# A change to a kernel

A Trainium2 kernel in Tile. Each change is traced through the code before it is run; then its result is given, and at the end why.

## The inputs

From the reference program:

~~~python
D_MODEL = 1024
BATCH = 1
SEQ = 1024
DEPTH = 1
DEC_BATCH = 8
DEC_SEQ = 1
PAST_LEN = 2048
PAGE_SIZE = 128
HEAD_DIM = 64
HEADS_PER_GROUP = 4
GROUPS = ((128, 1), (512, 4), (2048, 16))
N_GROUPS = len(GROUPS)
N_HEADS = HEADS_PER_GROUP * N_GROUPS
ATTN_WIDTH = N_HEADS * HEAD_DIM
ATTN_OUT_WIDTH = HEADS_PER_GROUP * HEAD_DIM
ROT_DIM = HEAD_DIM // 4
ROPE_THETA = 500000.0
C_CONV = D_MODEL
CONV_WIDTH = 31
D_FF = 2816
FFN_CONV_WIDTH = 3
EPS = 1e-6
NEG = -1e30
IN_WIDTH = 2 * C_CONV + 3 * ATTN_WIDTH + 2 * D_MODEL
SPLITS = (C_CONV, 2 * C_CONV, 2 * C_CONV + ATTN_WIDTH, 2 * C_CONV + 2 * ATTN_WIDTH,
          2 * C_CONV + 3 * ATTN_WIDTH, 2 * C_CONV + 3 * ATTN_WIDTH + D_MODEL)
kernel_name = 'hybrid_conformer_conv_dilated_swa_convffn_step'
_drawn_inputs = setup_inputs
def setup_inputs(seed: int = 0) -> dict:
    key = jax.random.key(seed)
    ks = iter(jax.random.split(key, 32))
    def nrm(shape, scale):
        return scale * jax.random.normal(next(ks), shape, jnp.float32)
    L = DEPTH
    w0, w1, w2 = GROUPS[0][0], GROUPS[1][0], GROUPS[2][0]
    kvs = lambda w: (L, DEC_BATCH, min(w, PAST_LEN), HEADS_PER_GROUP, HEAD_DIM)
    return {
        'x_prompt': nrm((BATCH, SEQ, D_MODEL), 1.0),
        'x_sample': nrm((DEC_BATCH, DEC_SEQ, D_MODEL), 1.0),
        'state_conv': nrm((L, DEC_BATCH, CONV_WIDTH - 1, C_CONV), 0.5),
        'cache_k_w128': nrm(kvs(w0), 1.0),
        'cache_v_w128': nrm(kvs(w0), 1.0),
        'cache_k_w512': nrm(kvs(w1), 1.0),
        'cache_v_w512': nrm(kvs(w1), 1.0),
        'cache_k_w2048': nrm(kvs(w2), 1.0),
        'cache_v_w2048': nrm(kvs(w2), 1.0),
        'state_ffn_conv': nrm((L, DEC_BATCH, FFN_CONV_WIDTH - 1, 2 * D_FF), 1.0),
        'g_mix': 1.0 + nrm((L, D_MODEL), 0.05),
        'w_in': nrm((L, D_MODEL, IN_WIDTH), D_MODEL ** -0.5),
        'w_dw': nrm((L, CONV_WIDTH, C_CONV), CONV_WIDTH ** -0.5),
        'b_dw': nrm((L, C_CONV), 0.02),
        'ln_g': 1.0 + nrm((L, C_CONV), 0.05),
        'ln_b': nrm((L, C_CONV), 0.02),
        'w_conv_out': nrm((L, C_CONV, D_MODEL), C_CONV ** -0.5),
        'w_attn_out': nrm((L, ATTN_OUT_WIDTH, D_MODEL), ATTN_OUT_WIDTH ** -0.5),
        'w_out': nrm((L, D_MODEL, D_MODEL), D_MODEL ** -0.5),
        'g_ffn': 1.0 + nrm((L, D_MODEL), 0.05),
        'w_up': nrm((L, D_MODEL, 2 * D_FF), D_MODEL ** -0.5),
        'w_fdw': nrm((L, FFN_CONV_WIDTH, 2 * D_FF), FFN_CONV_WIDTH ** -0.5),
        'b_fdw': nrm((L, 2 * D_FF), 0.02),
        'w_down': nrm((L, D_FF, D_MODEL), D_FF ** -0.5),
        'g_final': 1.0 + nrm((D_MODEL,), 0.05),
    }
def setup_inputs(seed=0):
    import zlib
    import numpy as np
    out = dict(_drawn_inputs(seed))
    spreads = {}
    factors = {'b_dw': 4.141, 'ln_g': 2.758, 'ln_b': 8.0, 'b_fdw': 4.031}
    for name, (base, spread) in spreads.items():
        noise = np.random.default_rng([zlib.crc32(name.encode()), seed]).standard_normal(out[name].shape)
        drawn = base * np.exp(spread * noise) if base else spread * noise
        out[name] = __import__('jax').numpy.asarray(drawn.astype(out[name].dtype))
    for name, factor in factors.items():
        out[name] = (out[name] * factor).astype(out[name].dtype)
    return out
~~~

## The kernel

This version passes the check below. Parts that the changes do not touch are left out, as marked.

~~~python
from collections import deque
from contextlib import ExitStack
import numpy as np
import concourse.bass as bass
import concourse.tile as tile
from concourse import mybir
from concourse._compat import with_exitstack
F32 = mybir.dt.float32
F32R = mybir.dt.float32r
AF = mybir.ActivationFunctionType
ALU = mybir.AluOpType
AX = mybir.AxisListType
P = 128
DM = 1024
SEQ = 1024
NS = 8
T = SEQ + NS
NC3 = 3
CW = T // NC3
KB = DM // P
DFF = 2816
NPAIR = DFF // P
EPS = 1e-6
NEG = -1e30
DILS = (1, 4, 16)
WINS = (128, 512, 2048)
SLOT = 1056
NSLOT = 32
WB = 3
PSA = {"mm": 4, "s": 1, "t": 1, "o": 1}
PSB = {"mm": 6, "s": 1, "t": 1}
ZB = 4
EARLY = 300
GAPS = (4, 3, 2)
LAG = 1
PACE = 3
POOLK = (0, 1, 2, 3)
TURNS = ((0, 0, 0, 1, 1, 1), (2, 2, 2, 2, 2, 3))
RATES = (2.6, 2)
R5 = 2.5
RA = (2.5, 2.5, 3, 3)
OMAJOR = 2
B_RATE = 1
FIN = ((0, 440), (440, 776), (776, T))
HALF = 64
OW = 2 * HALF + 4
CHUNKS = ((0, 2), (2, 6), (6, 12), (12, 18), (18, 22))
HT = T // 2
SUB = HT // 2
PLAIN = 2
class Queue:
    def __init__(self, engine, tie):
        self.engine, self.tie, self.held, self.last = engine, tie, False, None
    def __getattr__(self, name):
        op = getattr(self.engine, name)
        def issue(*args, **kwargs):
            ins = op(*args, **kwargs)
            if self.held:
                self.tie(self.last, ins)
                self.last = ins
            return ins
        return issue
@with_exitstack
def trunk_step(ctx: ExitStack, tc: tile.TileContext, A: dict):
    nc = tc.nc
    PS = bass.MemoryType.PSUM
    DR = bass.MemoryType.DRAM
    const = ctx.enter_context(tc.tile_pool(name="const", bufs=1))
    wp = ctx.enter_context(tc.tile_pool(name="wp", bufs=2))
    blk = ctx.enter_context(tc.tile_pool(name="blk", bufs=NSLOT))
    small = ctx.enter_context(tc.tile_pool(name="small", bufs=2))
    dram = ctx.enter_context(tc.tile_pool(name="dram", bufs=1, space=DR))
    psb = [tc.alloc_tile_pool(name="psa", bufs=1, space=PS)]
    ph = [tc.alloc_tile_pool(name="ph0", bufs=2)]
    def scratch(name, tag, w=4 * P):
        return ph[0].tile([P, w], F32, tag=tag, name=name)
    def slot(name, dt=F32, w=T):
        return blk.tile([P, SLOT], dt, tag="blk", name=name)[:, :w]
    psn = [PSA]
    def bank(name, tag="mm"):
        return psb[0].tile([P, 512], F32, tag=tag, name=name, bufs=psn[0][tag])
    def two_banks(name):
        return psb[0].tile([P, 2, 512], F32, tag="s", name=name, bufs=1)
    def wide(name):
        return psb[0].tile([P, NC3, 512], F32, tag="wide", name=name, bufs=2)
    def half_wide(name):
        return psb[0].tile([P, 512], F32, tag="wide", name=name, bufs=2)
    def v3(ap):
        return ap.rearrange("p (a b) -> p a b", a=NC3)
    later, second, third, taps = deque(), deque(), deque(), deque()
    def advance(queue):
        while queue:
            if callable(queue[0]):
                queue.popleft()()
                return
            try:
                next(queue[0])
                return
            except StopIteration:
                queue.popleft()
    def pump():
        advance(later)
        for _ in range(B_RATE):
            advance(second)
        advance(third)
        rate[1] += rate[0]
        while rate[1] >= 1:
            advance(taps)
            rate[1] -= 1
    rate = [0, 0]
    def drain():
        while later or second or third or taps:
            pump()
    def cs(c):
        return slice(c * CW, (c + 1) * CW)
    def load_const(name, shape):
        t = const.tile(list(shape), F32, name=f"c_{name}")
        nc.sync.dma_start(t, A[name])
        return t
# ... lines 120 to 122 left out
    anchor, last_tap = [None], [None]
    def after(first, then):
        if first is not None:
            tc.add_manual_dep(
                then.ins, first.ins.name,
                mybir.DependencyInfo(mybir.DependencyClass.NoSync, mybir.DependencyReason.DATA),
                reason="order",
            )
    def ready(first, then):
        tc.add_manual_dep(
            then.ins, first.ins.name,
            mybir.DependencyInfo(mybir.DependencyClass.Sync, mybir.DependencyReason.DATA),
            reason="together",
        )
    act, dve = Queue(nc.scalar, after), Queue(nc.vector, after)
    def hold(on):
        act.held = dve.held = on
        act.last = dve.last = None
    def fetch_w(src, name):
        n = src.shape[-1]
        raw = wp.tile([P, 1024], F32, tag="raw", name=f"raw_{name}")[:, :n]
        return raw, nc.sync.dma_start(raw, src)
    def w_tiles(name):
        return [wp.tile([P, 1024], F32R, tag=n, name=f"{n}_{name}", bufs=WB) for n in ("hi", "lo")]
    def split_w(raw, name, extra=False):
        if extra:
            hi, lo = (slot(f"{n}_{name}", F32R, 1024) for n in ("hi", "lo"))
        else:
            hi, lo = (t[:, :raw.shape[-1]] for t in w_tiles(name))
        with tc.high_priority(EARLY):
            act.activation(hi, raw, AF.Copy)
            dve.tensor_tensor(out=lo, in0=raw, in1=hi.bitcast(F32), op=ALU.subtract)
        return hi, lo
    def load_by_dma(src, name):
        raw, d = fetch_w(src, name)
        hi, lo = w_tiles(name)
        with tc.high_priority(EARLY):
            act.activation(hi, raw, AF.Copy)
            act.activation(lo, raw, AF.Copy, scale=-1.0)
            nc.gpsimd.dma_start(lo, src, accum_op=ALU.add)
        paced(d)
        return hi, lo
    def load_w(src, name, extra=False):
        raw, d = fetch_w(src, name)
        w = split_w(raw, name, extra)
        paced(d)
        return w
    def paced(d):
        n_weights[0] += 1
        if n_weights[0] % pace[0] == 0 and cache_jobs:
            dst, s = cache_jobs.pop(0)
            after(d, nc.sync.dma_start(dst, s))
    def product(ps, w, off, xh, xl, c, ks=None, late=False, behind=None):
        n = len(xh)
        sl = cs(c) if isinstance(c, int) else c
# ... lines 178 to 188 left out
    def mm_blocks(jobs, xh, xl):
        for c in range(NC3):
            for w, off, name, evac in jobs:
                ps = bank(f"{name}_{c}")
                product(ps, w, off, xh, xl, c)
                evac(c, ps[:, :CW])
                pump()
    def mm_wide(jobs, xh, xl, order):
        tiles = [wide(name) for _, _, name, _ in jobs]
        for j, c in order:
            w, off, _, evac = jobs[j]
            product(tiles[j][:, c, :], w, off, xh, xl, c)
            if c == NC3 - 1:
                evac(tiles[j][:, :, :CW])
    ONE = ((0, 0), (0, 1), (0, 2))
    def split(src, hi, lo):
        act.activation(hi, src, AF.Copy)
        dve.tensor_tensor(out=lo, in0=src, in1=hi.bitcast(F32), op=ALU.subtract)
    mean_col = const.tile([P, 1], F32, name="mean_col")
    nc.vector.memset(mean_col, 1.0 / DM)
    eps_col = const.tile([P, 1], F32, name="eps_col")
    nc.vector.memset(eps_col, EPS)
    onesm = const.tile([P, P], F32, name="onesm")
    nc.vector.memset(onesm, 1.0)
    TOFF = (0, 128, 216)
    ALL = (0, 1, 2)
    def offsets(n):
        return [*range(0, n - P + 1, P)] + [n - P] * (n % P > 0)
    def token_mean(s_tile, starts, name):
        ps = bank(f"tm_{name}", "t")
        for j, o in enumerate(starts):
            nc.tensor.matmul(ps[:, j:j + 1], s_tile[:, o:o + P], mean_col, start=True, stop=True)
        return ps[:, :len(starts)]
    def group_starts(*groups):
        return [c * CW + off for c in groups for off in TOFF]
    def rsqrt(ps, tmp):
        y, r, u = tmp
        act.activation(y, ps, AF.Sqrt, bias=eps_col)
        dve.reciprocal(r, y)
        dve.scalar_tensor_tensor(u, r, -0.5, r, ALU.mult, ALU.mult)
        dve.scalar_tensor_tensor(y, ps, EPS, u, ALU.add, ALU.mult)
        dve.scalar_tensor_tensor(r, y, 1.5, r, ALU.add, ALU.mult)
        return r
    def token_rstd(ps, name):
        t = small.tile([P, 3, 9], F32, tag="rs", name=f"rs_{name}")
        return rsqrt(ps, [t[:, i, :ps.shape[-1]] for i in range(3)])
    def spread(r, name, behind=None, n=CW, d=None, tag="s"):
        offs = offsets(n)
        m = len(offs)
        d = (scratch(f"diag_{name}", "sm", m * P) if d is None else d).rearrange("p (a b) -> p a b", a=m)
        dve.tensor_tensor(
            out=d,
            in0=ident.unsqueeze(1).broadcast_to([P, m, P]),
            in1=r.unsqueeze(2).broadcast_to([P, m, P]),
            op=ALU.mult,
        )
        ps = bank(f"sp_{name}", tag)
        for j, off in enumerate(offs):
            after(behind, nc.tensor.matmul(ps[:, off:off + P], onesm, d[:, j, :], start=True, stop=True))
        return ps[:, :n]
    def add_square(s, x, sl, first, name):
        n = sl.stop - sl.start
        if first:
            nc.scalar.activation(s[:, sl], x[:, sl], AF.Square)
            return
        if n == CW:
            q = scratch(f"sq_{name}", "pr", CW)
        else:
            q = scratch(f"sq_{name}", "ca", T)
        nc.scalar.activation(q, x[:, sl], AF.Square)
        nc.vector.tensor_tensor(out=s[:, sl], in0=s[:, sl], in1=q, op=ALU.add)
    def rms_rows(blocks, c, rps, gi, outs_h, outs_l, name, ks=range(KB)):
        ts = {}
        for i, k in enumerate((*ks, None)):
            if k is not None:
                ts[k] = scratch(f"nrm_{name}{k}{c}", "pk", CW)
                dve.scalar_tensor_tensor(ts[k], blocks[k][:, cs(c)], pv[:, gi, k:k + 1], rps, ALU.mult, ALU.mult)
            if i:
                split(ts[ks[i - 1]], outs_h[ks[i - 1]][:, cs(c)], outs_l[ks[i - 1]][:, cs(c)])
# ... lines 268 to 270 left out
    def load_x(c, ks=range(KB)):
        for k in ks:
            nc.sync.dma_start(xs[k][:, cs(c)], x_in[k][:, cs(c)])
    pv = load_const("pvec", [P, 7, KB])
    warm = const.tile([P, 1], F32, name="warm")
    nc.scalar.activation(warm, mean_col, AF.Sqrt)
    G_MIX, G_FFN, G_FIN, B_DW, LN_G, LN_B = range(6)
# ... lines 278 to 280 left out
    def load_rows(c):
        for off in TOFF:
            name = f"xrow{c}{off}"
            x_rows.append(scratch(name, "cu", T)[:, :DM] if len(x_rows) in (4, 5) else slot(name, F32, DM))
            nc.sync.dma_start(x_rows[-1], A["x_rows"][c * CW + off:c * CW + off + P])
    def load_first(o, name):
        first_w.append(fetch_w(w_in[o], name)[0])
    raw0 = scratch("raw_ag0", "ca", T)[:, :1024]
    PARTS = (slice(0, 2 * P), slice(2 * P, KB * P))
    nc.sync.dma_start(raw0[:, PARTS[0]], w_in[8][:, PARTS[0]])
    load_x(0, (0,))
    nc.sync.dma_start(raw0[:, PARTS[1]], w_in[8][:, PARTS[1]])
    load_x(0, range(1, KB))
    ident = load_const("ident", [P, P])
# ... lines 295 to 299 left out
    x_sum = small.tile([P, 9], F32, tag="mu", name="x_sum")
    def scaled_split(c, ks=range(KB), g=G_MIX):
        for k in ks:
            xk = xs[k][:, cs(c)]
            act.activation(hh[k][:, cs(c)], xk, AF.Copy, scale=pv[:, g, k:k + 1])
            dve.scalar_tensor_tensor(hl[k][:, cs(c)], xk, pv[:, g, k:k + 1], hh[k][:, cs(c)].bitcast(F32),
                                     ALU.mult, ALU.subtract)
# ... lines 307 to 309 left out
    def first_products(blocks, c):
        for i in blocks:
            pss[c, i] = bank(f"first{i}{c}")
            end[c] = product(pss[c, i], ws[i], 0, hh, hl, c, late=c == i == 0)
    def first_rows(c):
        for i in range(3 * c, 3 * c + 3):
            sq = scratch(f"sq_n1{i}", "ca", T)
            act.activation(sq[:, :DM], x_rows[i], AF.Square, scale=DM ** -0.5, accum_out=x_sum[:, i:i + 1])
        ps = spread(token_rstd(x_sum[:, 3 * c:3 * c + 3], f"n1{c}"), f"n1{c}", end[c])
        return lambda: act.activation(rows1[:, cs(c)], ps, AF.Copy)
    def first_evac(blocks, c):
        for i in blocks:
            dve.tensor_tensor(out=first_out[i][:, cs(c)], in0=pss[c, i][:, :CW], in1=rows1[:, cs(c)], op=ALU.mult)
    def rescale(c):
        rms_rows(xs, c, rows1[:, cs(c)], G_MIX, hh, hl, "n1")
    R1, R2 = (0, 1, 2), (3, 4)
    hold(True)
    hi0 = wp.tile([P, 1024], F32R, tag="hi", name="hi_ag0", bufs=WB)
    lo0 = wp.tile([P, 1024], F32R, tag="lo", name="lo_ag0", bufs=WB)
# ... lines 329 to 356 left out
    anchor[0] = dve.tensor_tensor(out=first_out[1], in0=first_out[1], in1=first_out[0], op=ALU.mult)
# ... lines 358 to 369 left out
    hsum = const.tile([P, KB, NS], F32, name="hsum")
    def history():
        for i in range(2):
            t = slot(f"hist{i}", F32, 960).rearrange("p (k b t) -> p k b t", k=4, b=NS)
            nc.sync.dma_start(t, A["conv_hist"][:, i * 960:(i + 1) * 960].rearrange("p (k b t) -> p k b t", k=4, b=NS))
            yield
            for k in range(4):
                nc.vector.tensor_tensor(out=t[:, k], in0=t[:, k],
                                        in1=wdw[:, 4 * i + k, 0:30].unsqueeze(1).broadcast_to([P, NS, 30]), op=ALU.mult)
                if k % 2:
                    yield
            nc.vector.tensor_reduce(out=hsum[:, 4 * i:4 * i + 4, :], in_=t, op=ALU.add, axis=AX.X)
            yield
    def rows_copy(dst, src, b0, b1, lead, part=(0, 1)):
        s = src[b0:b1, lead:].rearrange("b (p f) -> p b f", p=P)
        d = dst[b0:b1].rearrange("b (p f) -> p b f", p=P)
        n = s.shape[-1] // part[1]
        f = slice(part[0] * n, (part[0] + 1) * n)
        return d[:, :, f], s[:, :, f]
# ... lines 389 to 396 left out
    u_dram = [dram.tile([P, T], F32, name=f"u_dram{k}") for k in range(KB)]
    c_sum = scratch("c_sum", "ln", T)
    c_dram = [dram.tile([P, T], F32, name=f"c_dram{k}") for k in range(KB)]
    def in_jobs(*jobs, load=load_by_dma):
        mm_blocks([(load(w_in[o], name), 0, name, ev) for o, name, ev in jobs], hh, hl)
    def glu(j, sg=None, u=None):
        sg = sg or slot(f"sg{j}")
        u = u or slot(f"u{j}")
        def ev_gate(c, ps):
            nc.scalar.activation(sg[:, cs(c)], ps, AF.Sigmoid)
        def ev_lin(c, ps):
            anchor[0] = nc.vector.tensor_tensor(out=u[:, cs(c)], in0=ps, in1=sg[:, cs(c)], op=ALU.mult)
        def store():
            nc.gpsimd.dma_start(u_dram[j], u)
            nc.gpsimd.dma_start(A["o_u"][j], u[:, SEQ - 30:T])
        return ev_gate, ev_lin, store
    def conv_wide(j):
        w = wdw[:, j, :]
        u = scratch(f"cu{j}", "cu", T)
        nc.gpsimd.dma_start(u, u_dram[j])
        acc = scratch(f"ca{j}", "ca", T)
        nc.gpsimd.tensor_scalar(acc[:, :SEQ], u[:, :SEQ], w[:, 30:31], pv[:, B_DW, j:j + 1], ALU.mult, ALU.add)
        yield
        for d in range(1, 31):
            tap = nc.vector.scalar_tensor_tensor(
                acc[:, d:SEQ], u[:, :SEQ - d], w[:, 30 - d:31 - d], acc[:, d:SEQ], ALU.mult, ALU.add)
            after(anchor[0], tap)
            yield
        r = small.tile([P, NS], F32, tag="hr", name=f"hr{j}")
        last_tap[0] = tap
        after(tap, nc.vector.scalar_tensor_tensor(r, u[:, SEQ:T], w[:, 30:31], hsum[:, j, :], ALU.mult, ALU.add))
        nc.vector.tensor_scalar(acc[:, SEQ:T], r, pv[:, B_DW, j:j + 1], None, ALU.add)
        if j == 0:
            nc.scalar.activation(c_sum, acc, AF.Copy)
        else:
            nc.vector.tensor_tensor(out=c_sum, in0=c_sum, in1=acc, op=ALU.add)
        nc.gpsimd.dma_start(c_dram[j], acc)
    glus = [glu(0, *first_out[:2]), glu(1, *first_out[2:4]), glu(2, first_out[4])]
    for j in range(KB):
        if j > 2:
            glus.append(glu(j))
            in_jobs((8 + j, f"ag{j}", glus[j][0]))
        if j > 1:
            in_jobs((j, f"al{j}", glus[j][1]))
        if j == 0:
            taps.append(history())
            rate[0] = RATES[0]
        glus[j][2]()
        taps.append(conv_wide(j))
        if j == 2:
            rope_c, rope_s = slot("rope_c"), slot("rope_s")
            nc.sync.dma_start(rope_c, A["rope"][0])
            nc.sync.dma_start(rope_s, A["rope"][1])
    def perm(ap, g):
        return ap[:, :SEQ].rearrange("p (m r) -> p r m", r=DILS[g])
    def major(ap, g):
        return ap[:, :SEQ].rearrange("p (r m) -> p r m", r=DILS[g])
    def rope(t, g, name):
        p = slot(f"{name}p")
        nc.vector.stream_shuffle(p, t, [i ^ 8 for i in range(32)])
        nc.vector.tensor_tensor(out=t, in0=t, in1=rope_c, op=ALU.mult)
        nc.vector.tensor_tensor(out=p, in0=p, in1=rope_s, op=ALU.mult)
        if g == 0:
            nc.vector.tensor_tensor(out=t, in0=t, in1=p, op=ALU.add)
            return t
        r = slot(f"{name}r")
        nc.vector.tensor_tensor(out=major(r, g), in0=perm(t, g), in1=perm(p, g), op=ALU.add)
        nc.vector.tensor_tensor(out=r[:, SEQ:T], in0=t[:, SEQ:T], in1=p[:, SEQ:T], op=ALU.add)
        return r
    def copy_to(t, scale):
        def ev(c, ps):
            nc.scalar.activation(t[:, cs(c)], ps, AF.Copy, scale=scale)
        return ev
    o_dram = [[dram.tile([SEQ, OW], F32, name=f"o_dram{g}{p}") for p in range(2)] for g in range(3)]
    ss_dram = [dram.tile([2 * NS, 3, P + 1], F32, name=f"ss_dram{p}") for p in range(2)]
    pp_dram = [dram.tile([2, 3, NS, P + 1], F32, name=f"pp_dram{p}") for p in range(2)]
    v_own = const.tile([P, 6, NS], F32, name="v_own")
    def write_kv(t, g, p, kv):
        if g == 0:
            nc.gpsimd.dma_start(A[f"o_{kv}p128"][p], t[:, SEQ - P:SEQ])
        elif g == 1:
            nc.gpsimd.dma_start(A[f"o_{kv}p512"][p], t[:, :SEQ].rearrange("p (r m) -> p r m", r=4)[:, :, P:])
        else:
            nc.gpsimd.dma_start(A[f"o_{kv}p2048"][p], t[:, :SEQ])
        nc.gpsimd.dma_start(A[f"o_{kv}new"][2 * g + p], t[:, SEQ:T])
    def attention_unit(g, p):
# ... lines 483 to 490 left out
        if g:
# ... lines 492 to 494 left out
            vt = vr
        nc.vector.tensor_copy(v_own[:, b, :], vt[:, SEQ:T])
        write_kv(vt, g, p, "v")
        v = slot(f"vk{b}", F32, SEQ).rearrange("p (i c) -> p i c", c=P)
        ot = slot(f"ot{b}", F32, 8 * OW).rearrange("p (i c) -> p i c", c=OW)
        def values():
            ps = two_banks(f"vtr{b}")
            for i in range(8):
                nc.tensor.transpose(ps[:, i // 4, i % 4 * P:(i % 4 + 1) * P], vt[:, i * P:(i + 1) * P], ident)
            nc.scalar.activation(v, ps.rearrange("p h (i c) -> p (h i) c", c=P), AF.Copy)
        def keys(i):
            prev = (g == 0 and i > 0) or (g == 1 and i % 2 == 1)
            return (2 * P if prev else P), ((i - 1) * P if prev else i * P), prev
        probs, turned, exps = {}, {}, {}
        def scores(i, run, extra):
            nk, k0, prev = keys(i)
            mask = mask_d if g == 2 else (mask_b if prev else mask_b[:, P:])
            sm = scratch(f"sm{b}{i}", "sm").rearrange("p (h k) -> p h k", h=2)
            mx = ot[:, i, 2 * HALF:2 * HALF + 2]
            den = ot[:, i, 2 * HALF + 2:2 * HALF + 4]
            sps = two_banks(f"s{b}{i}")
            for h in range(2):
                hs = slice(h * HALF, (h + 1) * HALF)
                after(run[0], nc.tensor.matmul(sps[:, h, :nk], q[hs, i * P:(i + 1) * P], k[hs, k0:k0 + nk],
                                               start=True, stop=True))
            for products in extra:
                products(sps[:2 * NS, 0, 2 * P:3 * P + 1])
            extra.clear()
            for h in range(2):
                nc.vector.tensor_tensor_reduce(
                    out=sm[:, h, :nk], in0=sps[:, h, :nk], in1=mask, scale=1.0, scalar=-3e38,
                    op0=ALU.add, op1=ALU.max, accum_out=mx[:, h:h + 1])
            nm = small.tile([P, 2], F32, tag="nm", name=f"nm{b}{i}")
            anchor[0] = free[0] = nc.vector.tensor_scalar(nm, mx, -1.0, None, ALU.mult)
            probs[i] = scratch(f"pr{b}{i}", "pr").rearrange("p (h k) -> p h k", h=2)
            for h in range(2):
                exps[i] = nc.scalar.activation(probs[i][:, h, :nk], sm[:, h, :nk], AF.Exp, bias=nm[:, h:h + 1],
                                               accum_out=den[:, h:h + 1])
        def turn(i, run, gate):
            nk = keys(i)[0]
            tps = bank(f"pt{b}{i}", "t")
            for h in range(2):
                for kb in range(nk // P):
                    o = h * nk + kb * P
                    ins = nc.tensor.transpose(tps[:, o:o + P], probs[i][:, h, kb * P:(kb + 1) * P], ident)
                    for first in gate:
                        ready(first, ins)
                    after(run[0], ins)
            run[0] = ins
            turned[i] = scratch(f"pk{b}{i}", "pk")
            nc.scalar.activation(turned[i][:, :2 * nk], tps[:, :2 * nk], AF.Copy)
        def weigh(i, run, gate):
            nk, k0, _ = keys(i)
            ops = bank(f"o{b}{i}", "o")
            for h in range(2):
                for kb in range(nk // P):
                    o = h * nk + kb * P
                    run[0] = nc.tensor.matmul(ops[:, h * HALF:(h + 1) * HALF], turned[i][:, o:o + P],
                                              v[:, k0 // P + kb, h * HALF:(h + 1) * HALF],
                                              start=(kb == 0), stop=(kb == nk // P - 1))
                    for ins in gate:
                        ready(ins, run[0])
            nc.scalar.activation(ot[:, i, :2 * HALF], ops[:, :2 * HALF], AF.Copy)
        parts = {"scores": scores, "turn": turn, "weigh": weigh, "exps": exps}
        def store():
            if g == 0:
                nc.gpsimd.dma_start(o_dram[g][p].rearrange("(i t) c -> t i c", t=P), ot)
            elif g == 1:
                nc.gpsimd.dma_start(
                    o_dram[g][p].rearrange("(b j r) c -> j r b c", j=P, r=4),
                    ot.rearrange("p (r b) c -> p r b c", b=2))
            else:
                dst = o_dram[g][p].rearrange("(m t a) c -> a m t c", m=HALF, a=2)
                for a in range(2):
                    nc.gpsimd.dma_start(dst[a], ot[a * HALF:(a + 1) * HALF])
        def sample_scores():
            kc = slot(f"kc{b}", F32, NS * (P + 1)).rearrange("p (b j) -> p b j", b=NS)
            nc.sync.dma_start(kc[:, :, :P], A["kT"][b].rearrange("p (b j) -> p b j", b=NS))
            nc.vector.tensor_copy(kc[:, :, P:P + 1], k[:, SEQ:T].unsqueeze(2))
            qb = small.tile([P, 2 * NS * (NS + 1)], F32, tag="qb", name=f"qb{b}", bufs=1)
            nc.gpsimd.memset(qb, 0.0)
            qv = qb[:, :NS * (2 * NS + 1)].rearrange("p (b x) -> p b x", x=2 * NS + 1)
            for h in range(2):
                hs = slice(h * HALF, (h + 1) * HALF)
                nc.vector.tensor_copy(qv[hs, :, h * NS:h * NS + 1], q[hs, SEQ:T].unsqueeze(2))
            def products(sps):
                for i in range(NS):
                    nc.tensor.matmul(sps, qb[:, i * 2 * NS:(i + 1) * 2 * NS], kc[:, i, :],
                                     start=(i == 0), stop=(i == NS - 1))
                sc = small.tile([2 * NS, P + 1], F32, tag="sc", name=f"sc{b}", bufs=1)
                nc.vector.tensor_copy(sc, sps)
                nc.gpsimd.dma_start(ss_dram[p][:, g, :], sc)
            return products
        later.extend([lambda: None] * (3 if not units else 0))
        parts["samples"] = sample_scores
        units.append((parts, store))
# ... lines 591 to 594 left out
    units, extra, free = [], [], [None]
    STEPS = 6 * 8
# ... lines 597 to 621 left out
    def combine(p):
# ... lines 623 to 635 left out
        st = small.tile([P, 8, 8, 2], F32, tag="cmb", name=f"cmb{p}", bufs=1)
        mxs = [o[:, :, 2 * HALF:2 * HALF + 2] for o in parts]
        dens = [o[:, :, 2 * HALF + 2:2 * HALF + 4] for o in parts]
        m, f, den, t = st[:, 0], [st[:, 1 + g] for g in range(3)], st[:, 4], st[:, 5]
        after(anchor[0], nc.vector.tensor_tensor(out=m, in0=mxs[0], in1=mxs[1], op=ALU.max))
        nc.vector.tensor_tensor(out=m, in0=m, in1=mxs[2], op=ALU.max)
        for g in range(3):
            nc.vector.tensor_tensor(out=f[g], in0=mxs[g], in1=m, op=ALU.subtract)
        nc.scalar.activation(st[:, 1:4], st[:, 1:4], AF.Exp)
        sst = small.tile([2 * NS, 4], F32, tag="sst", name=f"sst{p}")
        nc.vector.tensor_reduce(out=sst[:, 0:1], in_=ssp, op=ALU.max, axis=AX.XY, negate=True)
        nc.scalar.activation(ssp, ssp, AF.Exp, bias=sst[:, 0:1], accum_out=sst[:, 1:2])
        yield
        nc.vector.tensor_tensor(out=den, in0=f[0], in1=dens[0], op=ALU.mult)
        for g in (1, 2):
            nc.vector.tensor_tensor(out=t, in0=f[g], in1=dens[g], op=ALU.mult)
            nc.vector.tensor_tensor(out=den, in0=den, in1=t, op=ALU.add)
        nc.vector.reciprocal(den, den)
        yield
        os_ = []
        for g in range(3):
            nc.vector.tensor_tensor(out=f[g], in0=f[g], in1=den, op=ALU.mult)
            o = parts[g][:, :, :2 * HALF].rearrange("p i (h d) -> p i h d", h=2)
            nc.vector.tensor_tensor(out=o, in0=o, in1=f[g].unsqueeze(3).broadcast_to([P, 8, 2, HALF]), op=ALU.mult)
            os_.append(parts[g][:, :, :2 * HALF])
            yield
        nc.vector.tensor_tensor(out=os_[0], in0=os_[0], in1=os_[1], op=ALU.add)
        nc.vector.tensor_tensor(out=os_[0], in0=os_[0], in1=os_[2], op=ALU.add)
# ... lines 664 to 667 left out
        for _ in range(GAPS[1]):
            yield
        ps = two_banks(f"otr{p}")
        for i in range(8):
            nc.tensor.transpose(ps[:, i // 4, i % 4 * P:(i % 4 + 1) * P], os_[0][:, i, :], ident)
        split(ps.rearrange("p a b -> p (a b)"), oT_h[:, :SEQ], oT_l[:, :SEQ])
        yield
        third.append(sample_out(p))
    def sample_out(p):
        while taps:
            yield
        acc = small.tile([P, 4, NS], F32, tag="so", name=f"so{p}")
        vcs, pbs = [], []
        def load(g):
            vc, pb = (scratch(f"{n}{g}{p}", t, T).rearrange("p (b j) -> p b j", b=NS)
                      for n, t in (("vc", "cu"), ("pb", "ca")))
            nc.sync.dma_start(vc[:, :, :P], A["vT"][2 * g + p].rearrange("p (b j) -> p b j", b=NS))
            for h in range(2):
                nc.gpsimd.dma_start(pb[h * HALF:(h + 1) * HALF], pp_dram[p][h, g].partition_broadcast(HALF))
            vcs.append(vc)
            pbs.append(pb)
        load(0)
        load(1)
        yield
        yield
        for g in range(3):
            vc, pb = vcs[g], pbs[g]
            after(last_tap[0], nc.vector.tensor_copy(vc[:, :, P:P + 1], v_own[:, 2 * g + p, :].unsqueeze(2)))
            for i in range(NS):
                after(last_tap[0], nc.vector.tensor_tensor_reduce(
                    out=pb[:, i, :], in0=pb[:, i, :], in1=vc[:, i, :], scale=1.0, scalar=0.0,
                    op0=ALU.mult, op1=ALU.add, accum_out=acc[:, g, i:i + 1]))
            if g == 0:
                load(2)
            yield
        nc.vector.tensor_tensor(out=acc[:, 3], in0=acc[:, 0], in1=acc[:, 1], op=ALU.add)
        nc.vector.tensor_tensor(out=acc[:, 3], in0=acc[:, 3], in1=acc[:, 2], op=ALU.add)
        split(acc[:, 3], oh[p][:, SEQ:T], ol[p][:, SEQ:T])
    c_norm = []
    def layer_norm():
        while taps:
            yield
        mub = scratch("mub", "ln", T)
        for c in ALL:
            ps = bank(f"lm{c}", "sto"[c])
            nc.tensor.matmul(ps[:, :CW], onesm, c_sum[:, cs(c)], start=True, stop=True)
            nc.scalar.activation(mub[:, cs(c)], ps[:, :CW], AF.Copy, scale=1.0 / DM)
        yield
        vs = scratch("vs", "ln", T)
        for k in range(KB):
            d = slot(f"cn{k}")
            c_norm.append(d)
            nc.gpsimd.dma_start(d, c_dram[k])
            with tc.high_priority(EARLY):
                nc.vector.tensor_tensor(out=d, in0=d, in1=mub, op=ALU.subtract)
                add_square(vs, d, slice(0, T), k == 0, f"lv{k}")
            if k % 2:
                yield
        for _ in range(GAPS[2]):
            yield
        rl = token_rstd(token_mean(vs, group_starts(*ALL), "lv"), "lv")
        yield
        yield
        rb = scratch("rb", "ln", T)
        for c in ALL:
            nc.scalar.activation(rb[:, cs(c)], spread(rl[:, 3 * c:3 * c + 3], f"lv{c}", tag="sto"[c]), AF.Copy)
        yield
        for k in range(KB):
            d = c_norm[k]
            with tc.high_priority(EARLY):
                nc.vector.tensor_tensor(out=d, in0=d, in1=rb, op=ALU.mult)
            if k % 2:
                yield
    rate[0] = RATES[1]
    for p, g in ((0, 0), (1, 0), (0, 1), (1, 1), (0, 2), (1, 2)):
        rate[0] = R5 if (p, g) == (1, 2) else RATES[1]
        attention_unit(g, p)
    for n in range(STEPS, STEPS + 3):
        later.append(lambda n=n: step(n))
    later.append(lambda: second.append(layer_norm()))
    sa_dram = [dram.tile([P, T], F32, name=f"sa_dram{k}") for k in range(KB)]
    mb_dram = [dram.tile([P, T], F32, name=f"mb_dram{k}") for k in range(KB)]
    sb_dram = [dram.tile([P, T], F32, name=f"sb_dram{k}") for k in range(KB)]
    last_sig = [None]
    def sig_to(t):
        def ev(c, ps):
            last_sig[0] = nc.scalar.activation(t[:, cs(c)], ps, AF.Sigmoid)
        return ev
    def times(t):
        def ev(c, ps):
            with tc.high_priority(EARLY):
                nc.vector.tensor_tensor(out=t[:, cs(c)], in0=ps, in1=t[:, cs(c)], op=ALU.mult)
        return ev
# ... lines 761 to 776 left out
    def swish(k):
        d = c_norm[k]
        after(last_sig[0], nc.scalar.activation(d, d, AF.Silu, scale=pv[:, LN_G, k:k + 1], bias=pv[:, LN_B, k:k + 1]))
        sh.append(slot(f"sh{k}", F32R))
        last_sig[0] = nc.scalar.activation(sh[k], d, AF.Copy)
    def rest(k):
        sl_.append(slot(f"sl{k}", F32R))
        nc.vector.tensor_tensor(out=sl_[k], in0=c_norm[k], in1=sh[k].bitcast(F32), op=ALU.subtract)
# ... lines 785 to 805 left out
    ph[0] = tc.alloc_tile_pool(name="ph1", bufs=1)
    mh, ml = [], []
    for j in range(KB):
# ... lines 809 to 813 left out
        a, b = slot(f"mh{j}", F32R), slot(f"ml{j}", F32R)
        def merge(sl, sa=sa, mb=mb, a=a, b=b):
            nc.vector.tensor_tensor(out=mb[:, sl], in0=mb[:, sl], in1=sa[:, sl], op=ALU.add)
            split(mb[:, sl], a[:, sl], b[:, sl])
        def gate(c, ps, ev=times(sa), merge=merge):
            ev(c, ps)
            merge(cs(c))
# ... lines 821 to 826 left out
    NO = 2 * NPAIR
# ... lines 828 to 840 left out
    psb[0] = tc.alloc_tile_pool(name="psc", bufs=1, space=PS, reuse_waits="tile")
    x1 = [slot(f"xr{j}") for j in range(KB)]
    x1_dram = [dram.tile([P, T], F32, name=f"x1_dram{k}") for k in range(KB)]
    g_dram = [dram.tile([P, T], F32, name=f"g_dram{j}") for j in range(NPAIR)]
    def add_to(t):
        def ev(ps):
            nc.vector.tensor_tensor(out=v3(t), in0=ps, in1=v3(t), op=ALU.add)
        return ev
    s2 = slot("s2")
    def out_job(j):
        nc.sync.dma_start(x1[j], x_in[j])
        return load_w(A["w_out"][j], f"wo{j}"), 0, f"xo{j}", add_to(x1[j])
    END = range(KB - 3, KB)
# ... lines 854 to 864 left out
    psb[0] = tc.alloc_tile_pool(name="psg", bufs=1, space=PS, reuse_waits="tile")
    def residual(c):
        for i, j in enumerate(END):
            w, off, _, _ = last[i]
            ps = bank(f"xo_{c}{j}")
            last_xo[0] = product(ps, w, off, mh, ml, c)
            nc.vector.tensor_tensor(out=x1[j][:, cs(c)], in0=ps[:, :CW], in1=x1[j][:, cs(c)], op=ALU.add)
            nc.gpsimd.dma_start(x1_dram[j][:, cs(c)], x1[j][:, cs(c)])
            add_square(s2, x1[j], cs(c), False, f"n2{j}{c}")
        r = token_rstd(token_mean(s2, group_starts(c), f"n2{c}"), f"n2{c}")
        nc.scalar.activation(rows2[:, cs(c)], spread(r, f"n2{c}"), AF.Copy)
    def normed(c):
        for k in range(KB + 1):
            if k < KB:
                xk = x1[k][:, cs(c)]
                nc.vector.scalar_tensor_tensor(xk, xk, pv[:, G_FFN, k:k + 1], rows2[:, cs(c)], ALU.mult, ALU.mult)
            if k:
                split(x1[k - 1][:, cs(c)], h2h[k - 1][:, cs(c)], h2l[k - 1][:, cs(c)])
# ... lines 883 to 888 left out
    def big(name):
        return ph[0].tile([P, T], F32, tag="z", name=name, bufs=ZB)
    def narrow_conv(o, z, acc, behind=None):
        after(behind, nc.scalar.activation(acc, z, AF.Identity, scale=wfd[:, o, 2:3], bias=bfd[:, o:o + 1]))
        for d, r in ((1, 1), (2, 0)):
            b = acc[:, d:SEQ]
            nc.vector.scalar_tensor_tensor(b, z[:, :SEQ - d], wfd[:, o, r:r + 1], b, ALU.mult, ALU.add)
        nc.vector.scalar_tensor_tensor(acc[:, SEQ:], z[:, SEQ:], wfd[:, o, 2:3], fpre[:, o, :], ALU.mult, ALU.add)
        nc.vector.tensor_copy(zt[:, o, :], z[:, SEQ - 2:])
        return acc
    def gated(j, ga, va):
        nc.scalar.activation(ga, ga, AF.Silu)
        nc.vector.tensor_tensor(out=va, in0=va, in1=ga, op=ALU.mult)
        nc.gpsimd.dma_start(g_dram[j], va)
# ... lines 903 to 910 left out
    def half(t, n):
        return t[:, n * HT:(n + 1) * HT]
    t5 = [slot(f"t5f{i}") for i in range(2)]
    T2, T7, T4 = [], [], []
    with tc.high_priority(2 * EARLY):
        for i in range(4):
            b11, b12 = half(x1[i], 0), half(x1[i], 1)
            b21, b22 = half(x1[i + 4], 0), half(x1[i + 4], 1)
            f7, f2, f4 = (ph[0].tile([P, HT], F32, tag=n, name=f"{n}t{i}") for n in ("s1", "s2", "s4"))
# ... lines 920 to 930 left out
        product(ps, w, 0, h2h, h2l, c, behind=last_xo[0])
        nc.scalar.activation(zs[3][:, cs(c)], ps[:, :CW], AF.Copy)
    for i in range(4):
        split(half(t5[i // 2], i % 2), half(h2h[i], 1), half(h2l[i], 1))
    def plain_conv(j, behind=None):
        gated(j, *[narrow_conv(plain[i][0], zs[i], slot(f"{plain[i][1]}c"), behind) for i in (2 * j, 2 * j + 1)])
    def rows_of(tiles):
        return [half(t, 0) for t in tiles], [half(t, 1) for t in tiles]
# ... lines 939 to 944 left out
    psb[0] = tc.alloc_tile_pool(name="psu", bufs=1, space=PS, reuse_waits="tile")
    def pair_weights(j, behind):
# ... lines 947 to 950 left out
        sa, sb = (ph[0].tile([P, 1024], F32, tag=n, name=f"{n}{j}") for n in ("sa", "sb"))
# ... lines 952 to 965 left out
        return w1, w2, w3, split_w(a22, f"wd{j}")
    def strassen_product(ps, w, off, x, first):
        xh, xl = x
        for s in range(2):
            for k in range(4):
                for i in range(3):
                    wk = w[i // 2][:, (off + k) * P:(off + k + 1) * P]
                    xk = (xl if i == 1 else xh)[k][:, s * SUB:(s + 1) * SUB]
                    nc.tensor.matmul(ps[:, s, :SUB], wk, xk, start=(first and k == 0 and i == 0),
                                     stop=(k == 3 and i == 2), skip_group_check=True)
    gh, gl = [None] * NPAIR, [None] * NPAIR
    def load_g(j):
        g = slot(f"g{j}")
        nc.sync.dma_start(g, g_dram[j])
        gh[j] = slot(f"gh{j}", F32R)
        gl[j] = slot(f"gl{j}", F32R) if j < CHUNKS[0][1] else ph[0].tile([P, T], F32R, tag="gl", name=f"gl{j}", bufs=7)
        split(g, gh[j], gl[j])
    x1 = [None] * KB
    def load_x1(o):
        if o < KB and x1[o] is None:
            x1[o] = slot(f"xs{o}")
            nc.sync.dma_start(x1[o], x1_dram[o])
    def v2(ap):
        return ap.rearrange("p (a b) -> p a b", a=2)
    c11_done = [None]
    def strassen_pair(j):
        w1, w2, w3, w4 = pair_weights(j, c11_done[0])
        first, last = j == PLAIN, j == NPAIR - 1
        a, b, c = (psb[0].tile([P, 2, 512], F32, tag="q", name=f"q{n}{j}", bufs=4) for n in "abc")
        d = psb[0].tile([P, 2, 512], F32, tag="q", name=f"qd{j}", bufs=4) if first or last else None
        pa, pb, pc, pd = (t[:, :, :SUB] if t is not None else None for t in (a, b, c, d))
        s1, s2, s4 = (v2(ph[0].tile([P, HT], F32, tag=n, name=f"{n}_{j}")) for n in ("s1", "s2", "s4"))
        zg, zv = big(f"ug{j}z"), big(f"uv{j}z")
        c11, c12, c21, c22 = v2(half(zg, 0)), v2(half(zg, 1)), v2(half(zv, 0)), v2(half(zv, 1))
        def take(out, ps, scale=1.0):
            with tc.high_priority(EARLY):
                return nc.scalar.activation(out, ps, AF.Copy, scale=scale)
        def add(out, x, y, op=ALU.add):
            with tc.high_priority(EARLY):
                return nc.vector.tensor_tensor(out=out, in0=x, in1=y, op=op)
# ... lines 1006 to 1055 left out
    psb[0] = ctx.enter_context(tc.tile_pool(name="psd", bufs=1, space=PS, reuse_waits="tile"))
    ph[0].release()
    ph[0] = ctx.enter_context(tc.tile_pool(name="ph2", bufs=2, reuse_waits="tile"))
    def down_jobs(ci):
        a, b = CHUNKS[ci]
        nk = b - a
        per = max(1, 8 // nk)
        for oo in range(KB // per):
            n = per * nk * P
            w = load_w(A["w_down"][:, a * DM + oo * n:a * DM + oo * n + n], f"wd{ci}{oo}")
            for o in range(oo * per, oo * per + per):
                load_x1(o)
                yield w, (o % per) * nk, f"dn{ci}{o}", add_to(x1[o])
                load_x1(o + 1)
    def down(ci):
        a, b = CHUNKS[ci]
        nxt = deque(range(*CHUNKS[ci + 1]))
        for i, job in enumerate(down_jobs(ci)):
            mm_wide([job], gh[a:b], gl[a:b], ONE)
            if i and nxt:
                load_g(nxt.popleft())
        if ci:
            pace[0] = 1
# ... lines 1079 to 1083 left out
    first, tiles = jobs[:2], [wide(f"dn_{i}") for i in range(2)]
# ... lines 1085 to 1096 left out
    LAST = len(FIN) - 1
    def tokens(c):
        return slice(*FIN[c])
    def last_block(o, c, ps):
        w, off, _, _ = jobs[o]
        sl = tokens(c)
        product(ps, w, off, gh[a:b], gl[a:b], sl)
        xk = x1[o][:, sl]
        evac = nc.vector.tensor_tensor(out=xk, in0=ps[:, :sl.stop - sl.start], in1=xk, op=ALU.add)
        q = s3q[:, :sl.stop - sl.start]
        nc.scalar.activation(q, xk, AF.Square)
        nc.vector.tensor_tensor(out=s3[:, sl], in0=s3[:, sl], in1=q, op=ALU.add)
        for _ in range(min(len(todo), TURNS[c - 1][o - OMAJOR])):
            todo.popleft()(evac)
    def last_rows(c, k, behind):
        xk = x1[k][:, tokens(c)]
        if k in POOLK:
            nc.scalar.activation(xk, xk, AF.Copy, scale=pv[:, G_FIN, k:k + 1])
            nc.gpsimd.tensor_tensor(out=xk, in0=xk, in1=rows2[:, tokens(c)], op=ALU.mult)
        else:
            after(behind, nc.vector.scalar_tensor_tensor(
                xk, xk, pv[:, G_FIN, k:k + 1], rows2[:, tokens(c)], ALU.mult, ALU.mult))
        nc.sync.dma_start(A["o_y"][k][:, tokens(c)], xk)
    def last_rstd(c):
        n = FIN[c][1] - FIN[c][0]
        return token_rstd(token_mean(s3, [FIN[c][0] + o for o in offsets(n)], f"n3{c}"), f"n3{c}")
# ... lines 1123 to 1129 left out
        todo.extend(lambda behind, c=c, k=k: last_rows(c, k, behind) for k in range(KB))
    turned, yg = [], {}
    t0, n = FIN[LAST][0], FIN[LAST][1] - FIN[LAST][0]
    def scale_out(o):
        yg[o] = slot(f"yg{o}", F32, n)
        nc.scalar.activation(yg[o], x1[o][:, tokens(LAST)], AF.Copy, scale=pv[:, G_FIN, o:o + 1])
    def turn_out(o):
        for i, off in enumerate(offsets(n)):
            nc.tensor.transpose(turned[o // 4][:, i, o % 4 * P:(o % 4 + 1) * P], yg[o][:, off:off + P], ident)
# ... lines 1139 to 1164 left out
_OUTS = {
# ... lines 1166 to 1175 left out
def _chan(v, n):
    return v.reshape(n, P).T
def _tiles(w):
    k, o = w.shape
    return w.reshape(k // P, P, o // P, P).transpose(2, 1, 0, 3).reshape(o // P, P, k)
# ... lines 1181 to 1228 left out
    kT, vT = [], []
# ... lines 1230 to 1236 left out
        vs = v[:, ::d].reshape(NS, P, 2, P)
# ... lines 1238 to 1262 left out
def kernel(**inputs):
# ... lines 1264 to 1268 left out
    for name, a in arrays.items():
        args[name] = nc.dram_tensor(name, a.shape, mybir.dt.from_np(a.dtype), kind="ExternalInput").ap()
    for name, shape in _OUTS.items():
        args[name] = nc.dram_tensor(name, shape, F32, kind="ExternalOutput").ap()
# ... lines 1273 to 1277 left out
~~~

## The check

Each version is built for the chip and then run in the instruction-level simulator with its race detector on. The run must end, and the outputs must be finite and agree with the reference within bounds. A version can fail by a data race, a semaphore race, a deadlock, NaN or inf, wrong values, a read of memory that it has not written, or a refusal by the build. The simulator fills memory that was never written with NaN and refuses most reads of bytes that still belong to an earlier tile. Tile gives a tile its slot at its first write; tiles of one tag take their slots in the order in which the code first writes them, while other ready work may be reordered; a deadlock over slots is found when the kernel is built. The race detector takes semaphore waits and drains, with what follows from them, as order. Queue order serves between TensorE's matmuls and transposes, except in the row-tile case below; on another engine it does not order a compute instruction's write after an earlier compute instruction's read, whatever the distance. It also counts as data races, when nothing orders them, two engines on one PSUM bank and 32-partition quadrant, reads included; two matmuls from different row tiles of one tiling mode into one bank and quadrant; and two Pool instructions in which different Q7 cores both read or both write the same 16 partitions, the cores being counted from each operand's start partition. A wait on an engine's compute instruction covers its earlier compute instructions. Most reads of SBUF or PSUM bytes last written under another tensor's name are refused, padding included.

## Change 1, to the kernel above

~~~diff
--- before.py
+++ after.py
@@ -33,6 +33,7 @@
 EARLY = 300
 GAPS = (4, 3, 2)
 LAG = 1
+KEPT = 6
 PACE = 3
 POOLK = (0, 1, 2, 3)
 TURNS = ((0, 0, 0, 1, 1, 1), (2, 2, 2, 2, 2, 3))
@@ -430,7 +431,10 @@
             nc.scalar.activation(c_sum, acc, AF.Copy)
         else:
             nc.vector.tensor_tensor(out=c_sum, in0=c_sum, in1=acc, op=ALU.add)
-        nc.gpsimd.dma_start(c_dram[j], acc)
+        if j < KEPT:
+            nc.gpsimd.dma_start(c_dram[j], acc)
+        convs.append(acc)
+    convs = []
     glus = [glu(0, *first_out[:2]), glu(1, *first_out[2:4]), glu(2, first_out[4])]
     for j in range(KB):
         if j > 2:
@@ -520,16 +524,17 @@
             for products in extra:
                 products(sps[:2 * NS, 0, 2 * P:3 * P + 1])
             extra.clear()
-            for h in range(2):
-                nc.vector.tensor_tensor_reduce(
-                    out=sm[:, h, :nk], in0=sps[:, h, :nk], in1=mask, scale=1.0, scalar=-3e38,
-                    op0=ALU.add, op1=ALU.max, accum_out=mx[:, h:h + 1])
             nm = small.tile([P, 2], F32, tag="nm", name=f"nm{b}{i}")
-            anchor[0] = free[0] = nc.vector.tensor_scalar(nm, mx, -1.0, None, ALU.mult)
             probs[i] = scratch(f"pr{b}{i}", "pr").rearrange("p (h k) -> p h k", h=2)
-            for h in range(2):
-                exps[i] = nc.scalar.activation(probs[i][:, h, :nk], sm[:, h, :nk], AF.Exp, bias=nm[:, h:h + 1],
-                                               accum_out=den[:, h:h + 1])
+            with tc.high_priority(EARLY):
+                for h in range(2):
+                    nc.vector.tensor_tensor_reduce(
+                        out=sm[:, h, :nk], in0=sps[:, h, :nk], in1=mask, scale=1.0, scalar=-3e38,
+                        op0=ALU.add, op1=ALU.max, accum_out=mx[:, h:h + 1])
+                anchor[0] = free[0] = nc.vector.tensor_scalar(nm, mx, -1.0, None, ALU.mult)
+                for h in range(2):
+                    exps[i] = nc.scalar.activation(probs[i][:, h, :nk], sm[:, h, :nk], AF.Exp, bias=nm[:, h:h + 1],
+                                                   accum_out=den[:, h:h + 1])
         def turn(i, run, gate):
             nk = keys(i)[0]
             tps = bank(f"pt{b}{i}", "t")
@@ -542,7 +547,8 @@
                     after(run[0], ins)
             run[0] = ins
             turned[i] = scratch(f"pk{b}{i}", "pk")
-            nc.scalar.activation(turned[i][:, :2 * nk], tps[:, :2 * nk], AF.Copy)
+            with tc.high_priority(EARLY):
+                nc.scalar.activation(turned[i][:, :2 * nk], tps[:, :2 * nk], AF.Copy)
         def weigh(i, run, gate):
             nk, k0, _ = keys(i)
             ops = bank(f"o{b}{i}", "o")
@@ -554,7 +560,8 @@
                                               start=(kb == 0), stop=(kb == nk // P - 1))
                     for ins in gate:
                         ready(ins, run[0])
-            nc.scalar.activation(ot[:, i, :2 * HALF], ops[:, :2 * HALF], AF.Copy)
+            with tc.high_priority(EARLY):
+                nc.scalar.activation(ot[:, i, :2 * HALF], ops[:, :2 * HALF], AF.Copy)
         parts = {"scores": scores, "turn": turn, "weigh": weigh, "exps": exps}
         def store():
             if g == 0:
@@ -673,28 +680,31 @@
         split(ps.rearrange("p a b -> p (a b)"), oT_h[:, :SEQ], oT_l[:, :SEQ])
         yield
         third.append(sample_out(p))
+    pbs = []
     def sample_out(p):
-        while taps:
+        while len(c_norm) < KB:
             yield
+        if not pbs:
+            pbs.extend(slot(f"pb{i}") for i in range(2))
         acc = small.tile([P, 4, NS], F32, tag="so", name=f"so{p}")
-        vcs, pbs = [], []
+        vcs = {}
         def load(g):
-            vc, pb = (scratch(f"{n}{g}{p}", t, T).rearrange("p (b j) -> p b j", b=NS)
-                      for n, t in (("vc", "cu"), ("pb", "ca")))
-            nc.sync.dma_start(vc[:, :, :P], A["vT"][2 * g + p].rearrange("p (b j) -> p b j", b=NS))
+            vcs[g] = scratch(f"vc{g}{p}", "cu", T).rearrange("p (b j) -> p b j", b=NS)
+            nc.gpsimd.dma_start(vcs[g][:, :, :P], A["vT"][2 * g + p].rearrange("p (b j) -> p b j", b=NS))
+            pb = pbs[(3 * p + g) % 2].rearrange("p (b j) -> p b j", b=NS)
             for h in range(2):
                 nc.gpsimd.dma_start(pb[h * HALF:(h + 1) * HALF], pp_dram[p][h, g].partition_broadcast(HALF))
-            vcs.append(vc)
-            pbs.append(pb)
         load(0)
         load(1)
         yield
-        yield
+        while len(sums_done) < KB:
+            yield
         for g in range(3):
-            vc, pb = vcs[g], pbs[g]
-            after(last_tap[0], nc.vector.tensor_copy(vc[:, :, P:P + 1], v_own[:, 2 * g + p, :].unsqueeze(2)))
+            vc, pb = vcs[g], pbs[(3 * p + g) % 2].rearrange("p (b j) -> p b j", b=NS)
+            behind = sums_done[-1]
+            after(behind, nc.vector.tensor_copy(vc[:, :, P:P + 1], v_own[:, 2 * g + p, :].unsqueeze(2)))
             for i in range(NS):
-                after(last_tap[0], nc.vector.tensor_tensor_reduce(
+                after(behind, nc.vector.tensor_tensor_reduce(
                     out=pb[:, i, :], in0=pb[:, i, :], in1=vc[:, i, :], scale=1.0, scalar=0.0,
                     op0=ALU.mult, op1=ALU.add, accum_out=acc[:, g, i:i + 1]))
             if g == 0:
@@ -703,10 +713,17 @@
         nc.vector.tensor_tensor(out=acc[:, 3], in0=acc[:, 0], in1=acc[:, 1], op=ALU.add)
         nc.vector.tensor_tensor(out=acc[:, 3], in0=acc[:, 3], in1=acc[:, 2], op=ALU.add)
         split(acc[:, 3], oh[p][:, SEQ:T], ol[p][:, SEQ:T])
-    c_norm = []
+    c_norm, sums_done = [], []
     def layer_norm():
+        while len(convs) < KEPT:
+            yield
+        for k in range(KEPT):
+            d = slot(f"cn{k}")
+            nc.gpsimd.dma_start(d, c_dram[k])
+            c_norm.append(d)
         while taps:
             yield
+        c_norm.extend(convs[KEPT:])
         mub = scratch("mub", "ln", T)
         for c in ALL:
             ps = bank(f"lm{c}", "sto"[c])
@@ -715,11 +732,9 @@
         yield
         vs = scratch("vs", "ln", T)
         for k in range(KB):
-            d = slot(f"cn{k}")
-            c_norm.append(d)
-            nc.gpsimd.dma_start(d, c_dram[k])
+            d = c_norm[k]
             with tc.high_priority(EARLY):
-                nc.vector.tensor_tensor(out=d, in0=d, in1=mub, op=ALU.subtract)
+                sums_done.append(nc.vector.tensor_tensor(out=d, in0=d, in1=mub, op=ALU.subtract))
                 add_square(vs, d, slice(0, T), k == 0, f"lv{k}")
             if k % 2:
                 yield
~~~

### Trace

1. Hunks in order.
 - `KEPT = 6`: a new constant.
 - `conv_wide`: the store to `c_dram[j]` only for j < 6; every `acc` (pool ph0, tag "ca") is appended to the new list `convs`.
 - `scores`: the mask/max, negate and Exp instructions go under `tc.high_priority(EARLY)`; the `nm` and `probs[i]` tile() calls come before it. Tags "sm", "nm", "pr", PSUM "s".
 - `turn` and `weigh`: the PSUM evacuations go under high priority. PSUM "t" and "o".
 - `sample_out`: waits on `c_norm` rather than `taps`; `pb` moves from tag "ca" to two shared "blk" slots; the `vT` load moves to the Pool queue; ordering is tied to `sums_done[-1]`.
 - `layer_norm`: cn0..cn5 are loaded early into "blk" slots; `c_norm.extend(convs[KEPT:])` makes c_norm[6] and c_norm[7] the conv tiles themselves; the subtraction handles go into `sums_done`.

2. Names and Python order. `convs = []` is placed after the body of `conv_wide`, but that body is a generator and runs first from `advance(taps)`, after the assignment. `convs.append(acc)` runs on the last resume of each generator, and `advance` pops the generator only on StopIteration. So `while taps: yield` in `layer_norm` ends with len(convs) = 8, and `convs[6:]` is ca6 and ca7. c_norm then has 8 entries. Closed by that append.

3. The store guard. For j = 0 and j = 5 the store runs; for j = 6 and 7 it does not. `layer_norm` reads `c_dram[k]` only for `range(KEPT)`, 0 to 5. Does anything printed read c_dram[6] or [7]? The only printed read is that loop, so no unwritten DRAM is read there.

4. The early loads cn0..cn5. `while len(convs) < KEPT: yield` places them in code after the sixth store was issued. The DMA reads what an earlier DMA wrote, through a dram-pool tile, and Tile tracks that read-after-write and waits on the store's completion. No order by queue is needed.

5. The priority hunks. Instructions and operands are the same as before. The `mx` written by VectorE is read by the negate and then by Exp as a bias; Tile's dependencies go with each access whatever the priority. PSUM tiles sps, tps and ops are still read by the same engines after their matmuls. `nm` is first written by the negate, in the same position relative to the other "nm" tiles. Nothing here changes a wait's existence.

6. `sample_out`. First resume with c_norm shorter than 8 yields. The two `pb` slots are taken once, and index (3p+g) % 2 alternates: p=0 gives 0,1,0, and p=1 gives 1,0,1. In p=0, load(2) is issued after the loop over g=0 read pb[0], so its write to slot 0 carries a write-after-read dependency Tile sees on the same tile. For p=1, load(0) writes pb[1], last used by g=1 of p=0, and load(1) writes pb[0], last used by g=2. These are in code order and tracked. `vcs[g][:, :, :P]` comes by DMA and column P by VectorE, so 129 columns per sample are written before the reduction reads them. The DMAs on the Pool queue touch DRAM and SBUF only, which is legal.

7. Does the wait on `sums_done` loop for ever in Python? `sample_out` sits in `third` and `layer_norm` in `second`; `pump` advances both, so `layer_norm` progresses by itself. The appends come from the k loop, eight in all. The Python part ends.

8. Now tag "ca". `ph[0]` at this stage is `tc.alloc_tile_pool(name="ph0", bufs=2)`, and `scratch` passes no bufs of its own, so "ca" has two slots. Writers in code order near the end: conv tiles ca5, ca6, ca7. After ca5's store and its add into `c_sum`, its slot goes to ca7; ca6 and ca7 then hold both slots.
 Before the change both were released after their store to DRAM. Now they live on as c_norm[6] and c_norm[7].

9. Question: does anything else ask for "ca" while they live? `pb` no longer does. But `layer_norm` calls `add_square(vs, d, slice(0, T), k == 0, f"lv{k}")`. Inside, n = 1032, and CW = 1032 // 3 = 344. So `if n == CW` fails and the branch is `q = scratch(f"sq_{name}", "ca", T)`. The first trip, k = 0, returns early after `nc.scalar.activation(s[:, sl], x[:, sl], AF.Square)`, taking no "ca" tile. The second trip, k = 1, makes sq_lv1 in "ca", first written by the ScalarE Square.

10. Follow the slot. sq_lv1 needs one of two slots, held by ca6 and ca7. A slot is released after all accessors of its tile. The printed accessors of ca6 still to come are: the subtraction and square at k = 6, `nc.vector.tensor_tensor(out=d, in0=d, in1=rb, op=ALU.mult)` in the last loop, and then `swish(k)`, which reads and rewrites `c_norm[k]`. ca7 has the same for k = 7.

11. Can those run before sq_lv1? The subtraction can in principle. The multiplication reads `rb`; rb is written from `spread(rl[...])`; rl comes from `token_rstd(token_mean(vs, ...))`; and vs is complete only after `out=s[:, sl], in0=s[:, sl], in1=q` for k = 1, whose q is sq_lv1. So sq_lv1 waits for ca6 or ca7 to be released, each release waits for the multiplication by rb, rb waits for vs, and vs waits for sq_lv1. The cycle is closed in printed lines alone.

12. Is there an escape? Could `ph[0]` be another pool by then? `ph[0] = tc.alloc_tile_pool(name="ph1", bufs=1)` comes after the definition of `swish`, and some lines between are left out. But sq_lv1 is asked for on the trip after cn0's, from the pump that runs during the gate products. `layer_norm` also takes `scratch("mub", "ln", T)` beside c_sum, meant for the two-slot ph0. Nothing printed suggests a pool swap in between, so "ca" is ph0's. Reordering ready work does not help, since the cycle is through data.

13. Remaining place: "blk" pressure. cn0..cn5 now take slots earlier and pb0, pb1 add two, while cn6 and cn7 take none. The total over 32 slots depends partly on left-out lines (step, attention_unit), and it is not needed for the finding.

14. Weighing. The cycle over the two "ca" slots holds on every schedule and is met at the first sq_lv tile, when the kernel is built. Everything else examined closes. The forecast is a deadlock over slots.

Verdict before the run: it deadlocks (chance of passing: 4 in 100).

### Result

The version deadlocked.

~~~text
DeadlockException: Deadlock detected!
Tile sq_lv1_6170 (needed by I-6171, InstActivation from kernel.py::259) is waiting for a slot of tag 'ca' of pool 'ph0' (bufs=2); all of that tag's slots are held by ca6_4615, ca7_5363.
Tile ob0_1_6867 (needed by I-6868, InstMatmult from kernel.py::187) is waiting for a slot of tag 'mm' of pool 'psa' (bufs=4); all of that tag's slots are held by ob0_0_6859, ob5_0_6821, ob5_1_6829, ob5_2_6837.
Tile hi_wco2_7185 (needed by I-7187, InstActivation from kernel.py::58) is waiting for a slot of tag 'hi' of pool 'wp' (bufs=3); all of that tag's slots are held by hi_wat0_6855, hi_wco0_6996, hi_wco1_7091.
Tile raw_wco4_7372 (needed by I-7373, InstDMACopy from kernel.py::145) is waiting for a slot of tag 'raw' of pool 'wp' (bufs=2); all of that tag's slots are held by raw_wco2_7183, raw_wco3_7277.
If the tiles on a line above must be live at the same time, raise bufs= for their tag or give some of them another tag.
  line 1288, in kernel: with tile.TileContext(nc, schedule_with_timeline_sim=True) as tc:
~~~

## Trying a fix

Steps 9 to 11 found this fault: `sq_lv1_6170` is refused tag 'ca' of 'ph0' (bufs=2), held by `ca6_4615` and `ca7_5363`. The full-width square needs scratch outside 'ca'. Third-width calls take `add_square`'s existing "pr" branch, keeping both kept tiles and adding no space.

~~~diff
--- before.py
+++ after.py
@@ -736,5 +736,6 @@
             with tc.high_priority(EARLY):
                 sums_done.append(nc.vector.tensor_tensor(out=d, in0=d, in1=mub, op=ALU.subtract))
-                add_square(vs, d, slice(0, T), k == 0, f"lv{k}")
+                for c in ALL:
+                    add_square(vs, d, cs(c), k == 0, f"lv{k}{c}")
             if k % 2:
                 yield
~~~

Each slice has 344 columns, so `n == CW` selects "pr", whose 512-column slots already serve `probs`; three slices cover all 1032 columns. Each square is freed after its add into `vs`, and `layer_norm` is queued behind the attention steps, so the cycle disappears. The risks left are a left-out holder of "pr" or "ca", pressure on the 32 "blk" slots, and a release of ph0 before the last read of `c_norm[7]`. Chance of passing: 77 in 100.

The patched version passed the check.

The pass confirms that the circle over the two "ca" slots is gone and that no left-out line stopped this build; the patched version was not run on a chip. It cures the fault and keeps the change whole. It gives up the single full-width pass: for k = 0 one square becomes three, and for k = 1 to 7 one square and one add become three of each. The `else` branch of `add_square` still takes "ca", so a full-width call made there while ca6 and ca7 live would need the same care.

## Why change 1 failed

Tile frees a slot only after all accessors of its tile, so a request must not feed an accessor of every tile that holds its tag's slots. That rule comes from how Tile generates releases. Before the change each conv tile was stored and reloaded into a "blk" slot, so its "ca" slot came free without waiting for the squares.

On a chip. The build stops while the instructions are being ordered, so no program exists and nothing reaches a chip.

The trace in hindsight. The forecast was right, for the right cause. Steps 8 to 11 decided it. The message also settles step 12: the pool was still ph0, where the trace had leaned on left-out lines. Step 13 left the "blk" count open; the message lists no wait on that tag, and the patched version, which takes no further "blk" slot, passes. Two details are wrong, and neither touches the forecast. Step 5 says that Exp reads `mx` as its bias, but it reads `nm`, the negated copy, in `bias=nm[:, h:h + 1]`. Step 10's list of printed accessors leaves out `rest(k)`, which reads `c_norm[k]`.

To carry over. When a change lengthens the life of a tile, as here in place of a store and reload, list every other request on that tile's tag within its new lifetime, helper functions included, and check whether one of them can find every slot held by tiles whose release depends on it.
